# A change to a kernel

A Trainium2 kernel in Tile for eight cores. Each change is traced through the code before it is run; then its result is given, and at the end why.

## The inputs

From the reference program:

~~~python
D_MODEL = 2048
BATCH = 1
SEQ = 256
DEPTH = 2
GRID_W = 64
CTX_LEN = 256
HEAD_DIM = 128
A_Q_HEADS = 8
A_KV_HEADS = 2
B_Q_HEADS = 8
B_KV_HEADS = 2
WINDOW = 128
ATTN_BLOCK = 128
ROPE_THETA = 10000.0
AXIS_DIM = HEAD_DIM // 2
Q_WIDTH = (A_Q_HEADS + B_Q_HEADS) * HEAD_DIM
KV_WIDTH = (A_KV_HEADS + B_KV_HEADS) * HEAD_DIM
ATTN_IN_WIDTH = Q_WIDTH + 2 * KV_WIDTH
HYENA_ORDER = 2
HYENA_IN_WIDTH = (HYENA_ORDER + 1) * D_MODEL
SHORT_CONV = 3
FILTER_EMB = 33
FILTER_HIDDEN = 64
DECAY_TARGET = 1e-2
FAST_DECAY_PCT = 0.3
SLOW_DECAY_PCT = 1.5
MAX_DECAY = math.log(DECAY_TARGET) / FAST_DECAY_PCT
MIN_DECAY = math.log(DECAY_TARGET) / SLOW_DECAY_PCT
D_FF = 4 * D_MODEL
N_MOD = 6
N_ATTN_LAYERS = (DEPTH + 1) // 2
N_HYENA_LAYERS = DEPTH // 2
EPS = 1e-6
kernel_name = 'hybrid_swa_axial_hyena_dit_block'
~~~

## The kernel

This version passes the check below. Parts that the changes do not touch are left out, as marked.

~~~python
import contextlib
import math
import ml_dtypes
import numpy as np
import concourse.bass as bass
from concourse import mybir
BF = mybir.dt.bfloat16
F32 = mybir.dt.float32
HF = mybir.dt.float16
ALU = mybir.AluOpType
ACTF = mybir.ActivationFunctionType
AX = mybir.AxisListType
# ... lines 13 to 31 left out
def _hf(a):
    return np.ascontiguousarray(np.asarray(a, np.float32)).astype(np.float16)
def _tables():
    t = {}
    i = np.arange(128)
    per = np.zeros((8, 128, 258), np.float32)
    m0 = np.where(i[None, :] <= i[:, None], 0.0, NEG)
    m1 = np.where(i[:, None] <= i[None, :], 0.0, NEG)
    for r in range(8):
        f = 1.0 if r >= 4 else 0.0
        if r < 4:
            per[r, :, 0:128] = m0
            per[r, :, 128:256] = m1
        per[r, :, 256] = f
        per[r, :, 257] = 1.0 - f
    t["per"] = _bf(per)
    tok = np.arange(256, dtype=np.float32)
    row, col = np.floor(tok / 64), tok % 64
    inv = (10000.0 ** (-np.arange(0, 64, 2, dtype=np.float32) / 64)).astype(np.float32)
    ar, ac = row[:, None] * inv[None], col[:, None] * inv[None]
# ... lines 52 to 58 stand in the diff
    fw = np.concatenate([np.cos(ph), np.sin(ph)], 1)
    t["fw"] = _hf(fw.reshape(2, 128, 384).transpose(1, 0, 2))
    ph = om[:, None] * (n[None] + 128)
    iv = np.concatenate([np.cos(ph), np.sin(ph)], 0) / 192
    t["iv"] = _hf(iv.reshape(4, 96, 256).transpose(1, 0, 2))
    lt = np.linspace(0.0, 1.0, 256).astype(np.float32)[:, None]
    w = (2.0 * np.pi * np.arange(256, dtype=np.float32)[:, None] / 256).astype(np.float32)
    fr = np.linspace(1e-4, 15, 16).astype(np.float32)[None]
    feats = np.concatenate([lt, np.cos(fr * w), -np.sin(fr * w)], 1)
# ... lines 68 to 75 left out
def kernel(tc, ins, outs):
    nc = tc.nc
    V, S, G, PE = nc.vector, nc.scalar, nc.gpsimd, nc.tensor
    tb = {k: nc.inline_tensor(v, name="tb_" + k) for k, v in _tables().items()}
    pid = nc.partition_id()
    kvid = pid // 2
    with contextlib.ExitStack() as es:
        cp = es.enter_context(tc.sbuf_pool(name="const", bufs=1))
# ... lines 84 to 105 stand in the diff
            t = wtile([128, a, b])
            wload(t[:], src3)
            return t
        def psum(tag, shape):
            return ps.tile(list(shape), F32, name=tag, tag=tag, bufs={"acc": 4, "mm": 2, "sm": 2}[tag])
        _n = [0]
        def tmp(shape, dt, tag, bufs=2):
            _n[0] += 1
            return wk.tile(list(shape), dt, name=f"{tag}_{_n[0]}", tag=tag, bufs=bufs)
        def mod_w_chunks(l, j):
            src = ins["mod_w"][l, :, bass.ds(pid * 256 + j * 2048, 256)].rearrange("(p k) c -> p k c", k=16)
            return [wchunk(src[:, h * 8 : h * 8 + 8, :], 8, 256) for h in range(2)]
        def half_chunks(ap):
            v = ap.rearrange("(r h p) c -> h p r c", h=2, p=128)
            return [wchunk(v[h], 8, 256) for h in range(2)]
        def w1_chunks(l):
            v = ins["mlp_w1"][l].rearrange("(r h p) c -> h p r c", h=2, p=128)
            return [[wchunk(v[h, :, 2 * i : 2 * i + 2, :], 2, 1024) for i in range(4)] for h in range(2)]
        def w2_chunks(l):
# ... lines 125 to 131 stand in the diff
        prow = cp.tile([64, 256], BF, name="prow")
        V.memset(prow[:], 0.0)
        def six(ap, n):
            return ap.rearrange("(j c) -> j c", j=n)
        S.dma_start(out=prow[0:6, :], in_=six(ins["mod_b"][0, :], 6)[:, bass.ds(pid * 256, 256)])
# ... lines 137 to 150 stand in the diff
            t = wtile([128, 8, 2, 128])
            for q in range(2):
                src = wi[:, bass.ds(kvid * 128 + 2048 + q * 512, 128)]
# ... lines 154 to 180 stand in the diff
        V.memset(onesb[:], 1.0)
        mhalf = cp.tile([128, 4], F32, name="mhalf")
        V.memset(mhalf[:], -0.5)
        def rsqrt(out, ss, scale):
            n = out.shape[-1]
            a = tmp([128, 4], F32, "rsq_a")
            V.tensor_scalar(a[:, 0:n], ss, scale, EPS, op0=ALU.mult, op1=ALU.add)
            G.tensor_tensor(out, a[:, 0:n], mhalf[:, 0:n], op=ALU.pow)
# ... lines 189 to 194 left out
        prmT = cp.tile([128, 2, 64], F32, name="prmT")
# ... lines 196 to 201 left out
        def do_mod(l, j, n=1):
# ... lines 203 to 214 left out
            bias = prmT[:, :, l * 6 + j : l * 6 + j + 1]
            if n == 2:
                bias = bias.to_broadcast([128, 2, 2])
            V.tensor_tensor(m[:, :, 0:n], pm[:, :, 0:n], bias, op=ALU.add)
            mods[l, j] = m
        def exchange(dst, src, pattern, kind, stream):
            with tc.collective(replica_groups=RG, shared_outs=[dst[:]], sems=1, stream=stream) as cc:
# ... lines 222 to 231 stand in the diff
        e0 = cp.tile([128, 2, 2, 2], F32, name="e0")
        t1 = tmp([128, 2, 2], F32, "t1")
        V.tensor_scalar(t1[:], mods[0, 1][:], 1.0, None, op0=ALU.add)
        V.tensor_tensor(e0[:, 0], t1[:], prmT[:, :, 12:13].to_broadcast([128, 2, 2]), op=ALU.mult)
        V.tensor_copy(e0[:, 1], mods[0, 0][:])
        e0r = cp.tile([128, 8, 8], F32, name="e0r")
# ... lines 238 to 254 stand in the diff
        G.tensor_scalar(nf[:], ff[:, 0:1], -NEG, 0.0, op0=ALU.mult, op1=ALU.add)
        G.tensor_scalar(nf1[:], ff[:, 1:2], -1.0, 0.0, op0=ALU.mult, op1=ALU.add)
        G.tensor_scalar(nsink[:], snk[:], nf1[:, 0:1], nf[:, 0:1], op0=ALU.mult, op1=ALU.add)
# ... lines 258 to 283 stand in the diff
                hT[s, h] = wtile([128, 8, 256], HF)
            for h in range(2):
                for r in range(8):
                    c = (r * 2 + h) * 128
                    pt = psum("mm" if r % 2 else "sm", (128, 256))
                    for t in range(2):
                        PE.matmul(
# ... lines 291 to 308 left out
        def sqsum(out, in_):
            j = tmp([128, 128], BF, "sqj")
            S.activation(j[:], in_, ACTF.Square, accum_out=out)
        def rblend(out, ss):
            rsqrt(out, ss, 1.0 / 128)
            V.tensor_scalar(out, out, ff[:, 0:1], ff[:, 1:2], op0=ALU.mult, op1=ALU.add)
        make_h(1)
        for t in range(2):
            pt = psum("acc", (128, 256))
            kv_mm(pt[:], 1, t)
            kss = tmp([128, 1], F32, "kss")
            sqsum(kss[:], pt[:, 0:128])
            S.activation(vv[:, 2 + t, :], pt[:, 128:256], ACTF.Copy)
# ... lines 322 to 332 stand in the diff
            pf = pt[:].rearrange("p h a b c -> p h (a b c)")
            kv_mm(pf[:, 2:4, :].rearrange("p h d -> p (h d)"), 0, t)
            for h in range(2):
                for r in range(8):
                    PE.matmul(
                        pf[:, 0:2, :].rearrange("p h d -> p (h d)"),
                        hT[0, h][:, r, t * 128 : t * 128 + 128],
                        wq[h][:, r, :],
# ... lines 341 to 425 stand in the diff
            for t in range(2):
                PE.matmul(
                    pt[:, t * 128 : t * 128 + 128], xown[:, t, h * 128 : h * 128 + 128], ident[:], start=True, stop=True
# ... lines 429 to 438 stand in the diff
            a = cp.tile([128, 2, 1], F32, name=f"A{l}{j}")
            V.tensor_scalar(a[:], mods[l, j][:, :, 0:1], 1.0, None, op0=ALU.add)
            V.tensor_tensor(a[:], a[:], prmT[:, :, gcol : gcol + 1], op=ALU.mult)
            return a
        def send_shift(l, j):
            snd = cp.tile([128, 2], BF, name=f"shs{l}{j}")
            V.tensor_copy(snd[:], mods[l, j][:, :, 0])
            rv = cp.tile([128, 8, 2], BF, name=f"shr{l}{j}")
            gather(rv, snd[:], f"sh{l}{j}")
            return rv
        class XSend:
            def __init__(self, i, A):
                self.i, self.A = i, A
                self.rv = [None, None]
                self.sq = tmp([128, 2, 256], BF, "xsq")
            def half(self, h, pt, g):
                V.scalar_tensor_tensor(xT[:, h, :], pt, g[:, h, 0:1], xT[:, h, :], op0=ALU.mult, op1=ALU.add)
                snd = tmp([128, 256], BF, "xsnd")
# ... lines 457 to 463 stand in the diff
                    for h in range(2):
                        PE.matmul(
                            pss[:, t : t + 1],
                            self.sq[:, h, t * 128 : t * 128 + 128],
                            onesb[:],
# ... lines 469 to 480 left out
                for t in range(2):
                    rb = tmp([128, 128], F32, "rbb")
# ... lines 483 to 486 left out
        def out_proj(w, rv, g, xs):
            pts = [psum("mm", (128, 256)) for _ in range(2)]
# ... lines 489 to 514 left out
        def bc2(rsb):
            return rsb[:].unsqueeze(1).to_broadcast([128, 2, 256])
        def proj(accs, w_of, n_tiles, rv, hs):
            for n in range(n_tiles):
                for r in range(8):
                    PE.matmul(
                        accs[n // 2][:, n % 2, :],
                        w_of(hs, r, n),
                        rv[hs][:, r, :],
                        start=(n % 2 == 0 and hs == 0 and r == 0),
                        stop=(hs == 1 and r == 7),
                    )
        def mlp_up(w1, xs, shr, l):
# ... lines 528 to 542 stand in the diff
                    S.activation(u[:, n % 2], t[:, n % 2], ACTF.Relu, bias=b1[:, n : n + 1])
                eng = V if q == 3 else G
                eng.tensor_tensor(hid[:, 2 * q : 2 * q + 2, :], u[:], u[:], op=ALU.mult)
            return hid
        def mlp_down(w2, hid, i, after_first):
            res = []
            def reduce(rv):
                pt = psum("sm", (128, 256))
# ... lines 551 to 553 left out
            for h in range(2):
                snd = tmp([128, 8, 256], BF, "ysnd")
                for q in range(4):
                    pt = psum("mm", (128, 2, 256))
# ... lines 558 to 561 left out
                    if q % 2:
                        V.tensor_copy(snd[:, 2 * q : 2 * q + 2, :], pt[:])
                    else:
                        S.activation(snd[:, 2 * q : 2 * q + 2, :], pt[:], ACTF.Copy)
                    if h == 1 and q == 2:
                        after_first(lambda: reduce(res[0]))
                rv = recv(i, h)
                exchange(rv, snd[:], "R p S f -> S p R f", "rearrange", f"e{i}{h}")
# ... lines 570 to 580 stand in the diff
        hv = ins["hy_w_in"][0]
        hw = {}
        for j in (2, 0, 1):
            hw[j] = half_chunks(hv[:, bass.ds(pid * 256 + j * 2048, 256)])
        hid = mlp_up(w1, xs, sh03, 0)
# ... lines 586 to 589 left out
        xs = XSend(4, Acol(1, 13, 1))
        red1 = mlp_down(w2, hid, 3, lambda red: xs.half(0, red()[:], mods[0, 5]))
        JS = (2, 0, 1)
        def hw_of(hs, r, n):
            return hw[JS[n // 2]][hs][:, r, (n % 2) * 128 : (n % 2) * 128 + 128]
        accs = [psum("acc", (128, 2, 256)) for _ in range(3)]
        proj(accs, hw_of, 6, xs.rv, 0)
        xs.half(1, red1()[:], mods[0, 5])
# ... lines 598 to 694 stand in the diff
        w1 = w1_chunks(1)
# ... lines 696 to 726 stand in the diff
            for n in (2 * q, 2 * q + 1):
                for r in range(8):
                    PE.matmul(accs[q][:, n % 2, :], hw_of(1, r, n), xs.rv[1][:, r, :], start=False, stop=(r == 7 and n % 2 == 1))
        class Conv:
            def __init__(self, z, o, h, gate):
                self.z, self.o, self.h, self.gate = z, o, h, gate
            def fwd(self):
                z, o, h = self.z, self.o, self.h
                p1 = psum("sm", (128, 2, 128))
# ... lines 736 to 738 left out
                V.tensor_copy(zt[:], p1[:])
                p2 = psum("mm", (96, 4, 128))
                for g in range(4):
                    for t in range(2):
                        PE.matmul(p2[:, g, :], fw[:, t, g * 96 : g * 96 + 96], zt[:, t, :], start=(t == 0), stop=(t == 1))
                X = tmp([96, 4, 128], BF, "X")
                S.activation(X[:], p2[:], ACTF.Copy)
# ... lines 746 to 767 stand in the diff
        c1 = [Conv(us[2, h], 0, h, lambda h: us[0, h]) for h in range(2)]
        proj2(1)
# ... lines 770 to 779 left out
        for h in range(2):
            z2 = c2[h].inv()
            rv = recv(5, h)
# ... lines 783 to 791 left out
        xs = XSend(6, Acol(1, 15, 4))
# ... lines 793 to 836 left out
~~~

## The check

Each version is built for the chip and then run in the instruction-level simulator with its race detector on. The run must end, and the outputs must be finite and agree with the reference within bounds. A version can fail by a data race, a semaphore race, a deadlock, NaN or inf, wrong values, a read of memory that it has not written, or a refusal by the build. The simulator fills memory that was never written with NaN and refuses most reads of bytes that still belong to an earlier tile. Tile gives a tile its slot at its first write; tiles of one tag take their slots in the order in which the code first writes them, while other ready work may be reordered; a deadlock over slots is found when the kernel is built. The race detector takes semaphore waits and drains, with what follows from them, as order. Queue order serves between TensorE's matmuls and transposes, except in the row-tile case below; on another engine it does not order a compute instruction's write after an earlier compute instruction's read, whatever the distance. It also counts as data races, when nothing orders them, two engines on one PSUM bank and 32-partition quadrant, reads included; two matmuls from different row tiles of one tiling mode into one bank and quadrant; and two Pool instructions in which different Q7 cores both read or both write the same 16 partitions, the cores being counted from each operand's start partition. A wait on an engine's compute instruction covers its earlier compute instructions. Most reads of SBUF or PSUM bytes last written under another tensor's name are refused, padding included.

## Change 1, to the kernel above

~~~diff
--- before.py
+++ after.py
@@ -52,7 +52,7 @@
     cos = np.concatenate([np.cos(ar), np.cos(ar), np.cos(ac), np.cos(ac)], 1)
     sin = np.concatenate([-np.sin(ar), np.sin(ar), -np.sin(ac), np.sin(ac)], 1)
     cs = np.stack([cos, sin], 1).reshape(2, 128, 2, 128).transpose(1, 0, 2, 3)
-    t["rope"] = np.ascontiguousarray(cs.astype(np.float32))
+    t["rope"] = _hf(cs)
     n = np.arange(256, dtype=np.float64)
     om = 2 * np.pi * (np.arange(192) + 0.5) / 384
     ph = n[:, None] * om[None]
@@ -84,22 +84,21 @@
         wp = es.enter_context(tc.sbuf_pool(name="wts", bufs=1))
         wk = es.enter_context(tc.sbuf_pool(name="work", bufs=1))
         ps = es.enter_context(tc.psum_pool(name="ps", bufs=1))
-        NW = 21
+        NW = 24
         DEPTH = 3
         wn = [0]
         wdma = []
+        gates = []
+        SYNC = mybir.DependencyInfo(mybir.DependencyClass.Sync, mybir.DependencyReason.DATA)
         def wtile(shape, dt=BF):
             wn[0] += 1
             return wp.tile(list(shape), dt, name=f"w{wn[0]}", tag="w", bufs=NW)
         def wload(dst, src):
             d = nc.sync.dma_start(out=dst, in_=src)
             if len(wdma) >= DEPTH:
-                tc.add_manual_dep(
-                    d.ins,
-                    wdma[-DEPTH].ins.name,
-                    mybir.DependencyInfo(mybir.DependencyClass.Sync, mybir.DependencyReason.DATA),
-                    reason="weight stream depth",
-                )
+                tc.add_manual_dep(d.ins, wdma[-DEPTH].ins.name, SYNC, reason="weight stream depth")
+            while gates:
+                tc.add_manual_dep(d.ins, gates.pop().ins.name, SYNC, reason="exchange before weights")
             wdma.append(d)
             return d
         def wchunk(src3, a, b):
@@ -125,7 +124,6 @@
             v = ins["mlp_w2"][l].rearrange("(k p) c -> k p c", p=128)
             return [wchunk(v[i].unsqueeze(1), 1, 2048) for i in range(8)]
         ident = cp.tile([128, 128], BF, name="ident")
-        S.dma_start(out=ident[:], in_=tb["identb"][:, :])
         crow = cp.tile([128, 2, 16], BF, name="crow")
         S.dma_start(out=crow[:, 0, :], in_=ins["c"][0, :].rearrange("(p k) -> p k", k=16))
         S.dma_start(out=crow[:, 1, :], in_=ins["c_ctx"][:].rearrange("(p k) -> p k", k=16))
@@ -137,14 +135,24 @@
         S.dma_start(out=prow[6:12, :], in_=six(ins["mod_b"][1, :], 6)[:, bass.ds(pid * 256, 256)])
         S.dma_start(out=prow[12:14, :], in_=ins["norm_mix_g"][:, :])
         S.dma_start(out=prow[14:16, :], in_=ins["norm_mlp_g"][:, :])
-        wm = {}
-        wm[0, 1] = mod_w_chunks(0, 1)
-        wm[0, 0] = mod_w_chunks(0, 0)
-        xin = {}
-        for s, nm in ((1, "ctx"), (0, "x")):
+        S.dma_start(out=ident[:], in_=tb["identb"][:, :])
+        wm, xin = {}, {}
+        def x_load(s, nm):
             for t in range(2):
                 xin[s, t] = wtile([128, 2048])
                 wload(xin[s, t][:], ins[nm][0, t * 128 : t * 128 + 128, :])
+        ld = nc.sync.dma_start
+        x_load(1, "ctx")
+        wm[0, 1] = mod_w_chunks(0, 1)
+        wm[0, 0] = mod_w_chunks(0, 0)
+        per = cp.tile([128, 258], BF, name="per")
+        ld(out=per[:], in_=tb["per"][bass.ds(pid, 1), :, :].rearrange("o p c -> (o p) c"))
+        rope = cp.tile([128, 2, 2, 128], HF, name="rope")
+        ld(out=rope[:], in_=tb["rope"][:, :, :, :])
+        gqk = cp.tile([128, 2, 128], BF, name="gqk")
+        ld(out=gqk[:, 0, :], in_=ins["attn_q_norm"][0:1, :].to_broadcast([128, 128]))
+        ld(out=gqk[:, 1, :], in_=ins["attn_k_norm"][0:1, :].to_broadcast([128, 128]))
+        x_load(0, "x")
         wkv, wq = [], []
         wi = ins["attn_w_in"][0]
         for h in range(2):
@@ -154,27 +162,8 @@
                 wload(t[:, :, q, :], src.rearrange("(r h p) c -> h p r c", h=2, p=128)[h])
             wkv.append(t)
         wq = half_chunks(wi[:, bass.ds(pid * 256, 256)])
-        S.dma_start(out=prow[16:19, :], in_=six(ins["hy_b_in"][0, :], 3)[:, bass.ds(pid * 256, 256)])
-        for k in range(3):
-            S.dma_start(
-                out=prow[19 + 3 * k : 22 + 3 * k, :], in_=six(ins["hy_conv_w"][0, k, :], 3)[:, bass.ds(pid * 256, 256)]
-            )
-        S.dma_start(out=prow[28:31, :], in_=six(ins["hy_conv_b"][0, :], 3)[:, bass.ds(pid * 256, 256)])
-        S.dma_start(out=prow[31:33, :], in_=ins["hy_skip"][0])
-        S.dma_start(out=prow[33:34, :], in_=ins["hy_b_out"][:, :])
-        S.dma_start(out=prow[34:35, :], in_=ins["final_g"][:].unsqueeze(0))
-        per = cp.tile([128, 258], BF, name="per")
-        S.dma_start(out=per[:], in_=tb["per"][bass.ds(pid, 1), :, :].rearrange("o p c -> (o p) c"))
-        rope = cp.tile([128, 2, 2, 128], F32, name="rope")
-        S.dma_start(out=rope[:], in_=tb["rope"][:, :, :, :])
-        gqk = cp.tile([128, 2, 128], BF, name="gqk")
-        S.dma_start(out=gqk[:, 0, :], in_=ins["attn_q_norm"][0:1, :].to_broadcast([128, 128]))
-        S.dma_start(out=gqk[:, 1, :], in_=ins["attn_k_norm"][0:1, :].to_broadcast([128, 128]))
         snk = cp.tile([128, 2], BF, name="snk")
-        S.dma_start(out=snk[:], in_=ins["attn_sink"][0:1, :].to_broadcast([128, 2]))
-        xown = wk.tile([128, 2, 256], BF, name="xown", tag="xsq", bufs=2)
-        for t in range(2):
-            S.dma_start(out=xown[:, t, :], in_=ins["x"][0, t * 128 : t * 128 + 128, bass.ds(pid * 256, 256)])
+        ld(out=snk[:], in_=ins["attn_sink"][0:1, :].to_broadcast([128, 2]))
         onesf = cp.tile([128, 128], F32, name="onesf")
         V.memset(onesf[:], 1.0)
         onesb = cp.tile([128, 1], BF, name="onesb")
@@ -222,10 +211,11 @@
                 (rv,) = cc.sems
                 inc = cc.remote_dma_broadcast_einops(dst[:], src, remote_sem=rv, **{kind: pattern})
                 cc.wait_inc(rv, inc, acquire=[dst[:]])
+                return cc.last_trigger
         def gather(dst, src, stream):
-            exchange(dst, src, "R p f -> S p R f", "repeat", stream)
+            return exchange(dst, src, "R p f -> S p R f", "repeat", stream)
         def recv(i, h):
-            return wk.tile([128, 8, 256], BF, name=f"recv{i}{h}", tag=f"recv{i % 3}{h}", bufs=1)
+            return wk.tile([128, 8, 256], BF, name=f"recv{i}{h}", tag=f"recv{i % 2}{h}", bufs=1)
         param_cols(0, 16)
         do_mod(0, 1, 2)
         do_mod(0, 0, 2)
@@ -238,17 +228,27 @@
         gather(e0r, e0[:].rearrange("p a h s -> p (a h s)"), "e0")
         ff = cp.tile([128, 2], F32, name="ff")
         G.tensor_copy(ff[:], per[:, 256:258])
-        geff = cp.tile([128, 2, 2, 2, 32], F32, name="geff")
+        geff = cp.tile([128, 3, 2, 2, 32], HF, name="geff")
         gf = geff[:].rearrange("p q a b c -> p q (a b c)")
-        G.tensor_scalar(gf, gqk[:], ff[:, 0:1], ff[:, 1:2], op0=ALU.mult, op1=ALU.add)
-        G.tensor_scalar(gf[:, 0, :], gf[:, 0, :], 128.0**-0.5, 0.0, op0=ALU.mult, op1=ALU.add)
-        rt = cp.tile([128, 2, 2, 2, 2, 2, 32], F32, name="rt")
+        G.tensor_scalar(gf[:, 1:3], gqk[:], ff[:, 0:1], ff[:, 1:2], op0=ALU.mult, op1=ALU.add)
+        G.tensor_scalar(gf[:, 1, :], gf[:, 1, :], 128.0**-0.5, 0.0, op0=ALU.mult, op1=ALU.add)
+        G.tensor_copy(gf[:, 0, :], gf[:, 1, :])
+        rt = cp.tile([128, 2, 2, 3, 2, 2, 32], HF, name="rt")
         ropev = rope[:].rearrange("p t s (a b c) -> p t s a b c", a=2, b=2)
         for t in range(2):
-            for q in range(2):
-                G.tensor_tensor(rt[:, t, q, 0], geff[:, q], ropev[:, t, 0], op=ALU.mult)
-                for b in range(2):
-                    G.tensor_tensor(rt[:, t, q, 1, :, b], geff[:, q, :, 1 - b], ropev[:, t, 1, :, b], op=ALU.mult)
+            G.tensor_tensor(
+                rt[:, t, 0].rearrange("p q a b c -> p q (a b c)"),
+                gf,
+                rope[:, t, 0, :].unsqueeze(1).to_broadcast([128, 3, 128]),
+                op=ALU.mult,
+            )
+            for b in range(2):
+                G.tensor_tensor(
+                    rt[:, t, 1, :, :, b],
+                    geff[:, :, :, 1 - b],
+                    ropev[:, t, 1, :, b].unsqueeze(1).to_broadcast([128, 3, 2, 32]),
+                    op=ALU.mult,
+                )
         nsink = cp.tile([128, 2], F32, name="nsink")
         nf = cp.tile([128, 1], F32, name="nf")
         nf1 = cp.tile([128, 1], F32, name="nf1")
@@ -258,26 +258,25 @@
         kT = wk.tile([128, 512], HF, name="kT")
         qT = wk.tile([128, 2, 256], HF, name="qT")
         vv = wk.tile([128, 4, 128], BF, name="vv")
-        xss = cp.tile([128, 2, 2], F32, name="xss")
+        xss = cp.tile([128, 2, 2, 2], F32, name="xss")
         xrs = cp.tile([128, 2, 2], F32, name="xrs")
         hT = {}
         def make_h(s):
             xn = {}
             for t in range(2):
                 xn[t] = wtile([128, 2048], HF)
-                if t == 0:
-                    S.activation(xn[t][:], xin[s, t][:], ACTF.Square, accum_out=xss[:, s, t : t + 1])
-                else:
-                    V.scalar_tensor_tensor(
-                        xn[t][:],
-                        xin[s, t][:],
-                        1.0,
-                        xin[s, t][:],
-                        op0=ALU.mult,
-                        op1=ALU.mult,
-                        accum_out=xss[:, s, t : t + 1],
-                    )
-            rsqrt(xrs[:, s, :], xss[:, s, :], 1.0 / 2048)
+                S.activation(xn[t][:, 0:1024], xin[s, t][:, 0:1024], ACTF.Square, accum_out=xss[:, s, 0, t : t + 1])
+                V.scalar_tensor_tensor(
+                    xn[t][:, 1024:2048],
+                    xin[s, t][:, 1024:2048],
+                    1.0,
+                    xin[s, t][:, 1024:2048],
+                    op0=ALU.mult,
+                    op1=ALU.mult,
+                    accum_out=xss[:, s, 1, t : t + 1],
+                )
+            V.tensor_tensor(xss[:, s, 0, :], xss[:, s, 0, :], xss[:, s, 1, :], op=ALU.add)
+            rsqrt(xrs[:, s, :], xss[:, s, 0, :], 1.0 / 2048)
             for t in range(2):
                 V.tensor_scalar(xn[t][:], xin[s, t][:], xrs[:, s, t : t + 1], None, op0=ALU.mult)
             for h in range(2):
@@ -322,11 +321,49 @@
             rk = tmp([128, 1], F32, "rk")
             rblend(rk[:], kss[:])
             kn = tmp([128, 128], HF, "kn")
-            V.scalar_tensor_tensor(kn[:], pt[:, 0:128], rk[:, 0:1], gf[:, 1, :], op0=ALU.mult, op1=ALU.mult)
+            V.scalar_tensor_tensor(kn[:], pt[:, 0:128], rk[:, 0:1], gf[:, 2, :], op0=ALU.mult, op1=ALU.mult)
             p2 = psum("sm", (128, 128))
             PE.matmul(p2[:], kn[:], ident[:], start=True, stop=True)
             V.tensor_copy(kT[:, 256 + t * 128 : 384 + t * 128], p2[:])
         make_h(0)
+        for j in (2, 4, 3):
+            wm[0, j] = mod_w_chunks(0, j)
+        ld(out=prow[16:19, :], in_=six(ins["hy_b_in"][0, :], 3)[:, bass.ds(pid * 256, 256)])
+        for k in range(3):
+            ld(
+                out=prow[19 + 3 * k : 22 + 3 * k, :], in_=six(ins["hy_conv_w"][0, k, :], 3)[:, bass.ds(pid * 256, 256)]
+            )
+        ld(out=prow[28:31, :], in_=six(ins["hy_conv_b"][0, :], 3)[:, bass.ds(pid * 256, 256)])
+        ld(out=prow[31:33, :], in_=ins["hy_skip"][0])
+        ld(out=prow[33:34, :], in_=ins["hy_b_out"][:, :])
+        ld(out=prow[34:35, :], in_=ins["final_g"][:].unsqueeze(0))
+        xown = wk.tile([128, 2, 256], BF, name="xown", tag="xsq", bufs=2)
+        for t in range(2):
+            ld(out=xown[:, t, :], in_=ins["x"][0, t * 128 : t * 128 + 128, bass.ds(pid * 256, 256)])
+        wo = half_chunks(ins["attn_w_out"][0])
+        identf = cp.tile([128, 128], F32, name="identf")
+        ld(out=identf[:], in_=tb["identf"][:, :])
+        noffs = cp.tile([128, 2], F32, name="noffs")
+        ld(out=noffs[:], in_=tb["noffs"][:, :])
+        delta = tmp([128, 256], F32, "f_delta", 1)
+        ld(out=delta[:], in_=tb["delta"][bass.ds(pid, 1), :].to_broadcast([128, 256]))
+        feats = tmp([33, 256], F32, "f_feats", 1)
+        ld(out=feats[:], in_=tb["feats"][:, :])
+        fprow = cp.tile([4, 64], BF, name="fprow")
+        for k, nm in enumerate(("hy_f_b1", "hy_f_freq1", "hy_f_b2", "hy_f_freq2")):
+            ld(out=fprow[k : k + 1, :], in_=ins[nm][0:1, :])
+        fw1 = cp.tile([33, 64], BF, name="fw1")
+        ld(out=fw1[:], in_=ins["hy_f_w1"][0])
+        fw2 = cp.tile([64, 64], BF, name="fw2")
+        ld(out=fw2[:], in_=ins["hy_f_w2"][0])
+        fw3 = tmp([64, 2, 256], BF, "f_w3", 1)
+        ld(
+            out=fw3[:],
+            in_=ins["hy_f_w3"][0].rearrange("k (o c) -> k o c", o=2)[:, :, bass.ds(pid * 256, 256)],
+        )
+        w1 = w1_chunks(0)
+        fw = cp.tile([128, 2, 384], HF, name="fw")
+        ld(out=fw[:], in_=tb["fw"][:, :, :])
         nrq, rqs = {}, {}
         for t in range(2):
             pt = psum("acc", (128, 4, 2, 2, 32))
@@ -341,85 +378,84 @@
                         start=(h == 0 and r == 0),
                         stop=(h == 1 and r == 7),
                     )
-            kss = tmp([128, 1], F32, "kss")
-            sqsum(kss[:], pf[:, 2, :])
-            qss = tmp([128, 2], F32, "qss")
-            for h in range(2):
-                sqsum(qss[:, h : h + 1], pf[:, h, :])
+            qk = tmp([128, 3, 2, 2, 32], HF, "qk")
+            qkf = qk[:].rearrange("p h a b c -> p h (a b c)")
+            S.activation(qkf, pf[:, 0:3, :], ACTF.Copy)
+            ssq = tmp([128, 3], F32, "ssq")
+            for h in (2, 0, 1):
+                sqsum(ssq[:, h : h + 1], pf[:, h, :])
             S.activation(vv[:, t, :], pf[:, 3, :], ACTF.Copy)
-            rk = tmp([128, 1], F32, "rk")
-            rblend(rk[:], kss[:])
-            dk = tmp([128, 128], HF, "dk")
-            V.tensor_scalar(dk[:], ident[:], rk[:, 0:1], None, op0=ALU.mult)
-            rqs[t] = tmp([128, 2], F32, "rq")
-            rblend(rqs[t][:], qss[:])
-            nrq[t] = tmp([128, 2], F32, "nrq")
-            V.tensor_scalar(nrq[t][:], rqs[t][:], -1.0, None, op0=ALU.mult)
-            ra = tmp([128, 3, 128], F32, "ra")
-            rb = tmp([128, 3, 2, 2, 32], F32, "rb")
-            rtf = rt[:].rearrange("p t q s a b c -> p t q s (a b c)")
-            V.tensor_tensor(ra[:, 2], pf[:, 2, :], rtf[:, t, 1, 0], op=ALU.mult)
+            rqs[t] = tmp([128, 3], F32, "rq")
+            rblend(rqs[t][:], ssq[:])
+            ra = tmp([128, 3, 128], HF, "ra")
+            rb = tmp([128, 3, 2, 2, 32], HF, "rb")
+            V.tensor_tensor(ra[:], qkf, rt[:, t, 0].rearrange("p q a b c -> p q (a b c)"), op=ALU.mult)
             for b in range(2):
-                V.tensor_tensor(rb[:, 2, :, b, :], pt[:, 2, :, 1 - b, :], rt[:, t, 1, 1, :, b, :], op=ALU.mult)
-            V.tensor_tensor(ra[:, 0:2], pf[:, 0:2, :], rtf[:, t, 0, 0].unsqueeze(1).to_broadcast([128, 2, 128]), op=ALU.mult)
-            for b in range(2):
-                V.tensor_tensor(
-                    rb[:, 0:2, :, b, :],
-                    pt[:, 0:2, :, 1 - b, :],
-                    rt[:, t, 0, 1, :, b, :].unsqueeze(1).to_broadcast([128, 2, 2, 32]),
-                    op=ALU.mult,
-                )
+                V.tensor_tensor(rb[:, :, :, b], qk[:, :, :, 1 - b], rt[:, t, 1, :, :, b], op=ALU.mult)
             qr = tmp([128, 3, 128], HF, "qr")
             V.tensor_tensor(qr[:], ra[:], rb[:].rearrange("p h a b c -> p h (a b c)"), op=ALU.add)
+            dk = tmp([128, 128], HF, "dk")
+            V.tensor_scalar(dk[:], ident[:], rqs[t][:, 2:3], None, op0=ALU.mult)
+            nrq[t] = tmp([128, 2], F32, "nrq")
+            V.tensor_scalar(nrq[t][:], rqs[t][:, 0:2], -1.0, None, op0=ALU.mult)
             p2 = psum("sm", (128, 3, 128))
             for h in range(3):
                 PE.matmul(p2[:, h, :], qr[:, h, :], dk[:] if h == 2 else ident[:], start=True, stop=True)
             V.tensor_copy(qT[:, :, t * 128 : t * 128 + 128], p2[:, 0:2, :])
             S.activation(kT[:, t * 128 : t * 128 + 128], p2[:, 2, :], ACTF.Copy)
-        orecv = []
-        for h in range(2):
-            st = tmp([128, 2, 8], F32, "st")
-            pT = tmp([128, 4, 256], BF, "pT")
-            pts, prs = {}, {}
-            for t in range(2):
-                pt = pts[t] = psum("mm", (128, 512))
-                PE.matmul(pt[:], qT[:, h, t * 128 : t * 128 + 128], kT[:], start=True, stop=False)
-                o = (1 - t) * 128
-                PE.matmul(pt[:, o : o + 128], ident[:], per[:, t * 128 : t * 128 + 128], start=False, stop=True)
-            for t in range(2):
-                V.tensor_reduce(st[:, t, 0:1], pts[t][:], axis=AX.X, op=ALU.max)
-                V.tensor_scalar(
-                    st[:, t, 1:2], st[:, t, 0:1], nrq[t][:, h : h + 1], nsink[:, h : h + 1], op0=ALU.mult, op1=ALU.min
-                )
-            for t in range(2):
-                prs[t] = tmp([128, 512], BF, "pr")
-                S.activation(
-                    prs[t][:], pts[t][:], ACTF.Exp, bias=st[:, t, 1:2], scale=rqs[t][:, h : h + 1], accum_out=st[:, t, 2:3]
-                )
-            V.tensor_tensor(
-                st[:, :, 3:4], st[:, :, 1:2], nsink[:, h : h + 1].unsqueeze(1).to_broadcast([128, 2, 1]), op=ALU.subtract
+        orecv, pts, prs, sts, pTs = [], {}, {}, {}, {}
+        def score(h, t):
+            pt = pts[h, t] = psum("acc", (128, 512))
+            PE.matmul(pt[:], qT[:, h, t * 128 : t * 128 + 128], kT[:], start=True, stop=False)
+            o = (1 - t) * 128
+            PE.matmul(pt[:, o : o + 128], ident[:], per[:, t * 128 : t * 128 + 128], start=False, stop=True)
+        def soft(h, t):
+            st = sts[h, t] = tmp([128, 8], F32, "st", 4)
+            V.tensor_reduce(st[:, 0:1], pts[h, t][:], axis=AX.X, op=ALU.max)
+            V.tensor_scalar(
+                st[:, 1:2], st[:, 0:1], nrq[t][:, h : h + 1], nsink[:, h : h + 1], op0=ALU.mult, op1=ALU.min
             )
-            S.activation(st[:, :, 4:5], st[:, :, 3:4], ACTF.Exp)
-            for t in range(2):
-                V.tensor_tensor(st[:, t, 5:6], st[:, t, 2:3], st[:, t, 4:5], op=ALU.add)
-                V.reciprocal(st[:, t, 6:7], st[:, t, 5:6])
-                dg = tmp([128, 128], BF, "dg")
-                V.tensor_scalar(dg[:], ident[:], st[:, t, 6:7], None, op0=ALU.mult)
-                p2 = psum("sm", (128, 4, 128))
-                for kt in range(4):
-                    PE.matmul(p2[:, kt, :], prs[t][:, kt * 128 : kt * 128 + 128], dg[:], start=True, stop=True)
-                if t:
-                    V.tensor_copy(pT[:, :, t * 128 : t * 128 + 128], p2[:])
-                else:
-                    S.activation(pT[:, :, t * 128 : t * 128 + 128], p2[:], ACTF.Copy)
-            po = psum("acc", (128, 256))
+            pr = prs[h, t] = tmp([128, 512], BF, "pr", 4)
+            S.activation(
+                pr[:], pts[h, t][:], ACTF.Exp, bias=st[:, 1:2], scale=rqs[t][:, h : h + 1], accum_out=st[:, 2:3]
+            )
+            S.activation(st[:, 4:5], nsink[:, h : h + 1], ACTF.Exp, scale=-1.0, bias=st[:, 1:2])
+        def turn(h, t):
+            st, pr = sts[h, t], prs[h, t]
+            if t == 0:
+                pTs[h] = tmp([128, 4, 256], BF, "pT")
+            V.tensor_tensor(st[:, 5:6], st[:, 2:3], st[:, 4:5], op=ALU.add)
+            V.reciprocal(st[:, 6:7], st[:, 5:6])
+            dg = tmp([128, 128], BF, "dg")
+            V.tensor_scalar(dg[:], ident[:], st[:, 6:7], None, op0=ALU.mult)
+            p2 = psum("sm", (128, 4, 128))
             for kt in range(4):
-                PE.matmul(po[:], vv[:, kt, :], pT[:, kt, :], start=(kt == 0), stop=(kt == 3))
+                PE.matmul(p2[:, kt, :], pr[:, kt * 128 : kt * 128 + 128], dg[:], start=True, stop=True)
+            if t:
+                V.tensor_copy(pTs[h][:, :, t * 128 : t * 128 + 128], p2[:])
+            else:
+                S.activation(pTs[h][:, :, t * 128 : t * 128 + 128], p2[:], ACTF.Copy)
+        def weigh(h):
+            po = psum("mm", (128, 256))
+            for kt in range(4):
+                PE.matmul(po[:], vv[:, kt, :], pTs[h][:, kt, :], start=(kt == 0), stop=(kt == 3))
             osend = tmp([128, 256], BF, "osend")
             V.tensor_copy(osend[:], po[:])
             rv = recv(1, h)
-            gather(rv, osend[:], f"e1{h}")
+            trig = gather(rv, osend[:], f"e1{h}")
             orecv.append(rv)
+            return trig
+        for h in range(2):
+            for t in range(2):
+                score(h, t)
+        for h in range(2):
+            for t in range(2):
+                soft(h, t)
+        for h in range(2):
+            for t in range(2):
+                turn(h, t)
+            trig = weigh(h)
+        gates.append(trig)
         xT = cp.tile([128, 2, 256], F32, name="xT")
         for h in range(2):
             pt = psum("sm", (128, 256))
@@ -429,10 +465,6 @@
                 )
             V.tensor_copy(xT[:, h, :], pt[:])
         param_cols(16, 35)
-        wo = half_chunks(ins["attn_w_out"][0])
-        for j in (2, 4, 3):
-            wm[0, j] = mod_w_chunks(0, j)
-        w1 = w1_chunks(0)
         for j in (2, 4, 3):
             do_mod(0, j)
         def Acol(l, gcol, j):
@@ -457,7 +489,7 @@
                 V.tensor_scalar(snd[:], xT[:, h, :], self.A[:, h, 0:1], None, op0=ALU.mult)
                 S.activation(self.sq[:, h, :], xT[:, h, :], ACTF.Square)
                 self.rv[h] = recv(self.i, h)
-                gather(self.rv[h], snd[:], f"e{self.i}{h}")
+                self.trig = gather(self.rv[h], snd[:], f"e{self.i}{h}")
             def norms(self):
                 pss = psum("sm", (128, 2))
                 for t in range(2):
@@ -528,15 +560,15 @@
             def w_of(hs, r, n):
                 return w1[hs][r // 2][:, r % 2, n * 128 : n * 128 + 128]
             accs = [psum("acc", (128, 2, 256)) for _ in range(4)]
-            proj(accs, w_of, 8, xs.rv, 0)
             b1 = cp.tile([128, 8], F32, name=f"b1{l}")
             col_bias(w_of, 8, shr, b1)
+            proj(accs, w_of, 8, xs.rv, 0)
             hid = tmp([128, 8, 256], BF, "hid", 1)
             for q in range(4):
                 for n in (2 * q, 2 * q + 1):
                     for r in range(8):
                         PE.matmul(accs[q][:, n % 2, :], w_of(1, r, n), xs.rv[1][:, r, :], start=False, stop=(r == 7 and n % 2 == 1))
-                t = tmp([128, 2, 256], F32, "mt")
+                t = tmp([128, 2, 256], F32, "hu")
                 V.tensor_tensor(t[:], accs[q][:], bc2(xs.rsb), op=ALU.mult)
                 u = tmp([128, 2, 256], BF, "mu")
                 for n in (2 * q, 2 * q + 1):
@@ -570,11 +602,89 @@
                 res.append(rv)
             return lambda: reduce(res[1])
         sh03 = send_shift(0, 3)
-        identf = cp.tile([128, 128], F32, name="identf")
-        S.dma_start(out=identf[:], in_=tb["identf"][:, :])
         xs = XSend(2, Acol(0, 14, 4))
+        fpT = cp.tile([64, 4], F32, name="fpT")
+        pf = psum("sm", (64, 4))
+        PE.matmul(pf[:], fprow[:], ident[0:4, 0:4], start=True, stop=True)
+        V.tensor_copy(fpT[:], pf[:])
+        fw1f = cp.tile([33, 64], F32, name="fw1f")
+        G.tensor_copy(fw1f[:], fw1[:])
+        fw2f = cp.tile([64, 64], F32, name="fw2f")
+        G.tensor_copy(fw2f[:], fw2[:])
+        MAGIC = 12582912.0
+        def sin_layer(out, pt, c):
+            u = tmp([64, 256], F32, "f_su", 1)
+            V.tensor_scalar(u[:], pt, fpT[:, c : c + 1], fpT[:, c + 1 : c + 2], op0=ALU.add, op1=ALU.mult)
+            n = tmp([64, 256], F32, "f_sn", 1)
+            V.tensor_scalar(n[:], u[:], 1.0 / (2 * math.pi), MAGIC, op0=ALU.mult, op1=ALU.add)
+            V.tensor_scalar(n[:], n[:], -MAGIC, None, op0=ALU.add)
+            V.scalar_tensor_tensor(u[:], n[:], -2 * math.pi, u[:], op0=ALU.mult, op1=ALU.add)
+            V.tensor_scalar(u[:], u[:], math.pi, -math.pi, op0=ALU.min, op1=ALU.max)
+            S.activation(out, u[:], ACTF.Sin)
+        decay = tmp([128, 2, 256], F32, "pT")
+        for t in range(2):
+            S.activation(decay[:, t, :], delta[:], ACTF.Exp, scale=noffs[:, t : t + 1])
+        p1 = psum("sm", (64, 256))
+        PE.matmul(p1[:], fw1f[:], feats[:], start=True, stop=True)
+        hid1 = tmp([64, 256], F32, "f_hid1", 1)
+        sin_layer(hid1[:], p1[:], 0)
+        p1 = psum("sm", (64, 256))
+        PE.matmul(p1[:], fw2f[:], hid1[:], start=True, stop=True)
+        hid2 = tmp([64, 256], BF, "f_hid2", 1)
+        sin_layer(hid2[:], p1[:], 2)
         out_proj(wo, orecv, mods[0, 2], xs)
+        gates.append(xs.trig)
+        hf = tmp([128, 2, 2, 256], BF, "P")
+        hsq = tmp([128, 2, 2, 256], BF, "P")
+        for t in range(2):
+            p1 = psum("sm", (128, 2, 256))
+            PE.matmul(
+                p1[:].rearrange("p o c -> p (o c)"),
+                hid2[:, t * 128 : t * 128 + 128],
+                fw3[:].rearrange("p o c -> p (o c)"),
+                start=True,
+                stop=True,
+            )
+            V.tensor_tensor(hf[:, t], p1[:], decay[:, t, :].unsqueeze(1).to_broadcast([128, 2, 256]), op=ALU.mult)
+            G.tensor_tensor(hsq[:, t], hf[:, t], hf[:, t], op=ALU.mult)
+        pn = psum("sm", (128, 4))
+        for o in range(2):
+            for h in range(2):
+                for t in range(2):
+                    PE.matmul(
+                        pn[:, o * 2 + h : o * 2 + h + 1],
+                        hsq[:, t, o, h * 128 : h * 128 + 128],
+                        onesb[:],
+                        start=(t == 0),
+                        stop=(t == 1),
+                    )
+        hn = cp.tile([128, 4], F32, name="hn")
+        rsqrt(hn[:], pn[:], 1.0)
+        hrn = cp.tile([128, 4], F32, name="hrn")
+        V.reciprocal(hrn[:], hn[:])
+        dsk = cp.tile([128, 4, 128], BF, name="dsk")
+        for o in range(2):
+            for h in range(2):
+                k = o * 2 + h
+                V.tensor_tensor(hrn[:, k : k + 1], hrn[:, k : k + 1], prmT[:, h, 31 + o : 32 + o], op=ALU.mult)
+                V.tensor_scalar(dsk[:, k, :], ident[:], hrn[:, k : k + 1], None, op0=ALU.mult)
+        Hf = cp.tile([96, 2, 4, 256], BF, name="Hf")
+        Hn = cp.tile([96, 2, 2, 256], BF, name="Hn")
+        for o in range(2):
+            for g2 in range(2):
+                p1 = psum("sm", (96, 2, 256))
+                for g in range(2):
+                    gg = g2 * 2 + g
+                    for t in range(2):
+                        PE.matmul(
+                            p1[:, g, :], fw[:, t, gg * 96 : gg * 96 + 96], hf[:, t, o, :], start=(t == 0), stop=(t == 1)
+                        )
+                V.tensor_copy(Hf[:, o, 2 * g2 : 2 * g2 + 2, :], p1[:])
+                if g2:
+                    S.activation(Hn[:, o], p1[:], ACTF.Copy, scale=-1.0)
         w2 = w2_chunks(0)
+        iv = cp.tile([96, 4, 256], HF, name="iv")
+        ld(out=iv[:], in_=tb["iv"][:, :, :])
         wm[0, 5] = mod_w_chunks(0, 5)
         for j in (1, 0):
             wm[1, j] = mod_w_chunks(1, j)
@@ -598,97 +708,6 @@
         xs.norms()
         b6 = cp.tile([128, 6], F32, name="b6")
         col_bias(hw_of, 6, sh10, b6)
-        fw = cp.tile([128, 2, 384], HF, name="fw")
-        S.dma_start(out=fw[:], in_=tb["fw"][:, :, :])
-        iv = cp.tile([96, 4, 256], HF, name="iv")
-        S.dma_start(out=iv[:], in_=tb["iv"][:, :, :])
-        feats = tmp([33, 256], F32, "f_feats", 1)
-        S.dma_start(out=feats[:], in_=tb["feats"][:, :])
-        noffs = cp.tile([128, 2], F32, name="noffs")
-        S.dma_start(out=noffs[:], in_=tb["noffs"][:, :])
-        delta = tmp([128, 256], F32, "f_delta", 1)
-        S.dma_start(out=delta[:], in_=tb["delta"][bass.ds(pid, 1), :].to_broadcast([128, 256]))
-        fprow = cp.tile([4, 64], BF, name="fprow")
-        for k, nm in enumerate(("hy_f_b1", "hy_f_freq1", "hy_f_b2", "hy_f_freq2")):
-            S.dma_start(out=fprow[k : k + 1, :], in_=ins[nm][0:1, :])
-        fw1 = cp.tile([33, 64], BF, name="fw1")
-        S.dma_start(out=fw1[:], in_=ins["hy_f_w1"][0])
-        fw2 = cp.tile([64, 64], BF, name="fw2")
-        S.dma_start(out=fw2[:], in_=ins["hy_f_w2"][0])
-        fw3 = tmp([64, 2, 256], BF, "f_w3", 1)
-        S.dma_start(
-            out=fw3[:],
-            in_=ins["hy_f_w3"][0].rearrange("k (o c) -> k o c", o=2)[:, :, bass.ds(pid * 256, 256)],
-        )
-        fpT = cp.tile([64, 4], F32, name="fpT")
-        pf = psum("sm", (64, 4))
-        PE.matmul(pf[:], fprow[:], ident[0:4, 0:4], start=True, stop=True)
-        V.tensor_copy(fpT[:], pf[:])
-        fw1f = cp.tile([33, 64], F32, name="fw1f")
-        G.tensor_copy(fw1f[:], fw1[:])
-        fw2f = cp.tile([64, 64], F32, name="fw2f")
-        G.tensor_copy(fw2f[:], fw2[:])
-        MAGIC = 12582912.0
-        def sin_layer(out, pt, c):
-            u = tmp([64, 256], F32, "f_su", 1)
-            V.tensor_scalar(u[:], pt, fpT[:, c : c + 1], fpT[:, c + 1 : c + 2], op0=ALU.add, op1=ALU.mult)
-            n = tmp([64, 256], F32, "f_sn", 1)
-            V.tensor_scalar(n[:], u[:], 1.0 / (2 * math.pi), MAGIC, op0=ALU.mult, op1=ALU.add)
-            V.tensor_scalar(n[:], n[:], -MAGIC, None, op0=ALU.add)
-            V.scalar_tensor_tensor(u[:], n[:], -2 * math.pi, u[:], op0=ALU.mult, op1=ALU.add)
-            V.tensor_scalar(u[:], u[:], math.pi, -math.pi, op0=ALU.min, op1=ALU.max)
-            S.activation(out, u[:], ACTF.Sin)
-        decay = tmp([128, 2, 256], F32, "f_decay", 1)
-        for t in range(2):
-            S.activation(decay[:, t, :], delta[:], ACTF.Exp, scale=noffs[:, t : t + 1])
-        p1 = psum("sm", (64, 256))
-        PE.matmul(p1[:], fw1f[:], feats[:], start=True, stop=True)
-        hid1 = tmp([64, 256], F32, "f_hid1", 1)
-        sin_layer(hid1[:], p1[:], 0)
-        p1 = psum("sm", (64, 256))
-        PE.matmul(p1[:], fw2f[:], hid1[:], start=True, stop=True)
-        hid2 = tmp([64, 256], BF, "f_hid2", 1)
-        sin_layer(hid2[:], p1[:], 2)
-        hf = tmp([128, 2, 2, 256], BF, "f_hf", 1)
-        hsq = tmp([128, 2, 2, 256], BF, "f_hsq", 1)
-        for t in range(2):
-            p1 = psum("sm", (128, 2, 256))
-            PE.matmul(
-                p1[:].rearrange("p o c -> p (o c)"),
-                hid2[:, t * 128 : t * 128 + 128],
-                fw3[:].rearrange("p o c -> p (o c)"),
-                start=True,
-                stop=True,
-            )
-            V.tensor_tensor(hf[:, t], p1[:], decay[:, t, :].unsqueeze(1).to_broadcast([128, 2, 256]), op=ALU.mult)
-            G.tensor_tensor(hsq[:, t], hf[:, t], hf[:, t], op=ALU.mult)
-        pn = psum("sm", (128, 4))
-        for o in range(2):
-            for h in range(2):
-                for t in range(2):
-                    PE.matmul(
-                        pn[:, o * 2 + h : o * 2 + h + 1],
-                        hsq[:, t, o, h * 128 : h * 128 + 128],
-                        onesb[:],
-                        start=(t == 0),
-                        stop=(t == 1),
-                    )
-        hn = cp.tile([128, 4], F32, name="hn")
-        rsqrt(hn[:], pn[:], 1.0)
-        Hf = cp.tile([96, 2, 4, 256], BF, name="Hf")
-        Hn = cp.tile([96, 2, 2, 256], BF, name="Hn")
-        for o in range(2):
-            for g2 in range(2):
-                p1 = psum("sm", (96, 2, 256))
-                for g in range(2):
-                    gg = g2 * 2 + g
-                    for t in range(2):
-                        PE.matmul(
-                            p1[:, g, :], fw[:, t, gg * 96 : gg * 96 + 96], hf[:, t, o, :], start=(t == 0), stop=(t == 1)
-                        )
-                V.tensor_copy(Hf[:, o, 2 * g2 : 2 * g2 + 2, :], p1[:])
-                if g2:
-                    S.activation(Hn[:, o], p1[:], ACTF.Copy, scale=-1.0)
         hwo = half_chunks(ins["hy_w_out"][0])
         for j in (2, 4, 3):
             wm[1, j] = mod_w_chunks(1, j)
@@ -696,31 +715,31 @@
         w2 = w2_chunks(1)
         wm[1, 5] = mod_w_chunks(1, 5)
         us = {}
+        wsum = cp.tile([128, 2, 3], F32, name="wsum")
+        G.tensor_tensor(wsum[:], prmT[:, :, 19:22], prmT[:, :, 22:25], op=ALU.add)
+        G.tensor_tensor(wsum[:], wsum[:], prmT[:, :, 25:28], op=ALU.add)
         def u_finish(q):
             j = JS[q]
             b = tmp([128, 2], F32, "mb")
             V.tensor_tensor(b[:], b6[:, 2 * q : 2 * q + 2], prmT[:, :, 16 + j], op=ALU.add)
-            t = tmp([128, 2, 256], F32, "mt")
-            V.tensor_tensor(t[:], accs[q][:], bc2(xs.rsb), op=ALU.mult)
-            for h in range(2):
-                u = tmp([128, 258], F32, "hu")
-                G.memset(u[:, 0:1], 0.0)
-                G.memset(u[:, 257:258], 0.0)
-                S.activation(u[:, 1:257], t[:, h], ACTF.Identity, bias=b[:, h : h + 1])
+            t = tmp([128, 2, 258], F32, "hu")
+            G.tensor_scalar(t[:, :, 0], b[:], -1.0, 0.0, op0=ALU.mult, op1=ALU.add)
+            G.tensor_scalar(t[:, :, 257], b[:], -1.0, 0.0, op0=ALU.mult, op1=ALU.add)
+            b2 = tmp([128, 2], F32, "mb2")
+            G.tensor_tensor(b2[:], b[:], wsum[:, :, j], op=ALU.mult)
+            G.tensor_tensor(b2[:], b2[:], prmT[:, :, 28 + j], op=ALU.add)
+            V.tensor_tensor(t[:, :, 1:257], accs[q][:], bc2(xs.rsb), op=ALU.mult)
+            for h in range(2):
                 acc = tmp([128, 256], F32, "hacc")
                 S.activation(
-                    acc[:],
-                    u[:, 1:257],
-                    ACTF.Identity,
-                    scale=prmT[:, h, 22 + j : 23 + j],
-                    bias=prmT[:, h, 28 + j : 29 + j],
+                    acc[:], t[:, h, 1:257], ACTF.Identity, scale=prmT[:, h, 22 + j : 23 + j], bias=b2[:, h : h + 1]
                 )
                 V.scalar_tensor_tensor(
-                    acc[:], u[:, 0:256], prmT[:, h, 19 + j : 20 + j], acc[:], op0=ALU.mult, op1=ALU.add
+                    acc[:], t[:, h, 0:256], prmT[:, h, 19 + j : 20 + j], acc[:], op0=ALU.mult, op1=ALU.add
                 )
                 o = wk.tile([128, 256], BF, name=f"u{j}{h}")
                 V.scalar_tensor_tensor(
-                    o[:], u[:, 2:258], prmT[:, h, 25 + j : 26 + j], acc[:], op0=ALU.mult, op1=ALU.add
+                    o[:], t[:, h, 2:258], prmT[:, h, 25 + j : 26 + j], acc[:], op0=ALU.mult, op1=ALU.add
                 )
                 us[j, h] = o
         def proj2(q):
@@ -746,22 +765,23 @@
                 hs = slice(h * 128, h * 128 + 128)
                 P = self.P = tmp([96, 4, 2, 128], BF, "P")
                 V.tensor_tensor(P[:, 0], X[:, 0:2], Hf[:, o, 0:2, hs], op=ALU.mult)
+                G.tensor_tensor(P[:, 2], X[:, 2:4], Hn[:, o, :, hs], op=ALU.mult)
                 V.tensor_tensor(P[:, 1], X[:, 0:2], Hf[:, o, 2:4, hs], op=ALU.mult)
-                V.tensor_tensor(P[:, 2], X[:, 2:4], Hn[:, o, :, hs], op=ALU.mult)
                 V.tensor_tensor(P[:, 3], X[:, 2:4], Hf[:, o, 0:2, hs], op=ALU.mult)
             def inv(self):
                 z, o, h = self.z, self.o, self.h
                 p1 = psum("sm", (128, 256))
+                k = o * 2 + h
+                PE.matmul(p1[:], dsk[:, k, :], z[:], start=True, stop=False)
                 n = 0
-                for a, base in ((0, 0), (1, 2), (2, 0), (3, 2)):
+                for a, base in ((0, 0), (1, 2), (3, 2), (2, 0)):
                     for g in range(2):
-                        PE.matmul(p1[:], self.P[:, a, g, :], iv[:, base + g, :], start=(n == 0), stop=(n == 7))
+                        PE.matmul(p1[:], self.P[:, a, g, :], iv[:, base + g, :], start=False, stop=(n == 7))
                         n += 1
-                y = tmp([128, 256], F32, "cy")
-                S.activation(y[:], p1[:], ACTF.Copy, scale=hn[:, o * 2 + h : o * 2 + h + 1])
-                V.scalar_tensor_tensor(y[:], z[:], prmT[:, h, 31 + o : 32 + o], y[:], op0=ALU.mult, op1=ALU.add)
                 zz = tmp([128, 256], BF, f"cz{o}{h}", 1)
-                V.tensor_tensor(zz[:], y[:], self.gate(h)[:], op=ALU.mult)
+                V.scalar_tensor_tensor(
+                    zz[:], p1[:], hn[:, k : k + 1], self.gate(h)[:], op0=ALU.mult, op1=ALU.mult
+                )
                 return zz
         proj2(0)
         u_finish(0)
~~~

### Trace

1. Hunks in order.
- `rope` table fp16. NW 21→24 on tag "w" (4 KiB each); `gates` list and `SYNC` dependency added to `wload`.
- `ident` load moved behind `prow` loads. ctx weights load first; `per`, `rope`, `gqk`, `snk` move to `nc.sync`.
- `exchange` returns `cc.last_trigger`; `recv` tags go from `i % 3` to `i % 2`.
- `geff` becomes [128,3,2,2,32] fp16, `rt` [128,2,2,3,2,2,32] fp16.
- `xss` gains a halves axis; both squares are split between S and V.
- Late loads, `xown`, `wo`, filter inputs, `w1`, `fw` are placed after `make_h(0)`.
- q/k stage copies PSUM to `qk`; the softmax is split into score/soft/turn/weigh.
- Filter work moves around `out_proj`; `hf`, `hsq` take tag "P", `decay` takes "pT"; `dsk` is new.
- `mlp_up`: `col_bias` before `proj`, tag "hu". `u_finish` folds the bias. Conv: one product goes to G, and the skip goes through `dsk`.

2. Space. Growth: w +12 KiB, `pr` +2, "hu" about +2, `qk` +1.5, `dsk` +1. Shrinkage: recv −8, "mt" −4 if unused elsewhere, `hf`/`hsq` −4, `decay` −2, `cy` −2, `ra`/`rb` −3, `rope`/`rt`/`geff` about −2.25. The net is negative by several KiB. PSUM tags stay at 4+2+2 banks.

3. Can the 24 "w" slots lock? First-write order: ctx 1-2, mod 3-6, x 7-8, wkv 9-10, wq 11-12, xn 13-14, hT1 15-16, xn 17-18, hT0 19-20, mods (2,4,3) 21-26, wo 27-28, w1 29-36. Before the q/k loop reads `wkv`, the tiles that can be released are 1-8, 13-18, which is 14. Tiles 9-12 and 19-36 remain: 22 slots, below 24. Thus `w1` is written without waiting for the later q/k matmuls. Next, w2 (8), wm05 (2), wm1 (4), hw (6) with w1 (8) make 28; the last four wait for `mlp_up` to release w1, and `mlp_up` needs no hw tile. Later hw 6 + hwo 2 + mods 6 + w1 8 = 22, two of w2 fit and the rest wait for the hw projections, whose `hw` tiles are already loaded and whose other operand, `xs.rv` from e4, needs none of the waiting tiles. No cycle.

4. Do the gates close a cycle? `gates.append(trig)` follows `weigh(1)`; no `wload` lies between it and `gates.append(xs.trig)`, so both are popped by the first load of `w2_chunks(0)`. That load waits for the e2 trigger. The trigger needs `wo`, `orecv`, `mods[0, 2]`, all from loads earlier on the sync queue. Every core sends e1 and e2 before its own w2. There is no back edge. The behaviour of `cc.last_trigger` is not printed; the name is taken as the builder's.

5. Does `recv{i % 2}` let a peer overwrite data still being read? Exchange 3 lands where exchange 1 lay. A core sends e3 only after `hid`, which needs both halves of e2 from every peer; a peer's halves of e2 are made from `out_proj` over `orecv`. So its e1 reads that feed both sends are over, presuming the omitted body of `out_proj` contracts both halves for each output, as its operand list suggests. Likewise e4 follows the e3 reduction and the e2 projection, e5 needs e4, whose sends consumed e3, and e6 needs e5, which follows the projections of e4. Locally, the new tile also waits for release of the old one.

6. Rope and norm shapes. `cs` is [p,t,s,d]; `_hf` keeps it. `gf[:, 1:3]` takes `gqk` (q,k), row 1 is scaled, row 0 copied from 1: q,q,k. `rt[:, t, 0]` is [128,3,128] against a cosine broadcast; for sine, output, `geff[:, :, :, 1 - b]` and the broadcast are all [128,3,2,32]. Every Pool operand starts at partition 0, so each core reads its own writes. `kn` now takes `gf[:, 2, :]`, which is k. Correct index.

7. q/k loop, t=0 and t=1. `S.activation(qkf, pf[:, 0:3, :], ACTF.Copy)` fills `qk` before V reads it; S alone reads that bank. `ssq` columns 0,1 are q, 2 is k; `rsqrt` uses n=3 of the four columns of `mhalf`. `dk` uses column 2, `nrq` columns 0:2. "rq" and "nrq" have two buffers for two trips. fp16 rounding here is about 2^-11, comparable with the `qr` cast that already existed.

8. `make_h`: is any `xss` element unwritten? S fills [s,0,t], V fills [s,1,t] for t=0,1; then V adds half 1 into half 0 and `rsqrt` reads half 0. The 1024-wide halves tile 2048. Tile places the semaphores for the S→V reads.

9. Softmax. Four "acc" tiles hold the scores (h,t), after the two q/k "acc" tiles release. `st` and `pr` have four buffers, matching four live pairs. Old sink term: exp(st1 − nsink); new: scale −1 on `nsink`, bias st1, identical. Column 3 is never read. `turn` fills `pTs[h]` halves before `weigh(h)`. `decay`, third on "pT", waits for `weigh(0)`, which is independent of it.

10. Filter moved. `fprow`, `fw1`, `fw2`, `fw3`, `feats`, `delta`, `noffs`, `fw` are all written by `ld` before the gate. `prow` rows 16-34 arrive before `param_cols(16, 35)`; the overwrite of the zeroed rows after `param_cols(0, 16)` is a tracked dependency. `xown` precedes the `xT` matmuls and the first `XSend`. `hf` and `hsq` (2048 bytes each) occupy the two "P" slots, and conv `P` (also 2048) waits for the Hf matmuls, which need no conv.

11. Skip through PE. `hrn` = skip/hn, `dsk` = diag(hrn); matmul gives z·skip/hn, the eight products add, and V multiplies by `hn` and the gate: (conv·hn + z·skip)·gate, as before. `pn` plus EPS is positive, so the reciprocal is finite. The first matmul has start=True over all 128×256, the eighth product stops. V has one PSUM tensor, legal under the Trainium skill's PSUM page. `P[:, 2]` on G is SBUF only, and uses different bytes from V's three.

12. `u_finish`. u = t + b inside and 0 outside, so padding t = −b is right at columns 0 and 257. Token 0: w0·(−b) + w1·t0 + w2·t1 + b·(w0+w1+w2) + bias = w1·u0 + w2·u1 + bias. A middle token gives all three terms and token 255 mirrors token 0. `wsum` sums columns 19:22, 22:25, 25:28, so index j matches. G reads `b`, an SBUF tile, never `accs`.

13. `col_bias` ahead of `proj` needs w1 and the shift gather, both issued earlier. "sm" is presumably its bank, its body being omitted; it does not use `accs` by its printed arguments.

14. No fault was found on the printed lines. The riskiest access is the remote write into `recv{i % 2}`, closed by `self.trig = gather(self.rv[h], snd[:], ...)`, whose data follow the reads of the previous exchange. Residual doubt lies in `cc.last_trigger` and the omitted bodies. The forecast is a pass.

Verdict before the run: it passes the check (chance of passing: 80 in 100).

### Result

The version passed the check.

## Why change 1 passed

A near version deadlocked:

~~~text
concourse.bass_interp.DeadlockException: Deadlock detected!
Tile recv30_1624 (needed by I-1626, InstRemoteDMABroadcastHostgenTriggerAnt from kernel.py::248) is waiting for a slot of tag 'recv10' of pool 'work' (bufs=1); all of that tag's slots are held by recv10_757.
Tile w29_345 (needed by I-346, InstActivation from kernel.py::306) is waiting for a slot of tag 'w' of pool 'wts' (bufs=24); all of that tag's slots are held by w10_150, w11_153, w12_155, w13_159, w14_161, w15_163, w16_165, w17_167, w18_169, w19_182, w1_124, w20_184, w21_205, w22_207, w23_209, w24_211, w25_213, w26_215, w27_217, w28_219, w2_126, w7_143, w8_145, w9_147.
[cut]
~~~

From that version to this one:

~~~diff
--- before.py
+++ after.py
@@ -165,42 +165,4 @@
         snk = cp.tile([128, 2], BF, name="snk")
         ld(out=snk[:], in_=ins["attn_sink"][0:1, :].to_broadcast([128, 2]))
-        for j in (2, 4, 3):
-            wm[0, j] = mod_w_chunks(0, j)
-        ld(out=prow[16:19, :], in_=six(ins["hy_b_in"][0, :], 3)[:, bass.ds(pid * 256, 256)])
-        for k in range(3):
-            ld(
-                out=prow[19 + 3 * k : 22 + 3 * k, :], in_=six(ins["hy_conv_w"][0, k, :], 3)[:, bass.ds(pid * 256, 256)]
-            )
-        ld(out=prow[28:31, :], in_=six(ins["hy_conv_b"][0, :], 3)[:, bass.ds(pid * 256, 256)])
-        ld(out=prow[31:33, :], in_=ins["hy_skip"][0])
-        ld(out=prow[33:34, :], in_=ins["hy_b_out"][:, :])
-        ld(out=prow[34:35, :], in_=ins["final_g"][:].unsqueeze(0))
-        xown = wk.tile([128, 2, 256], BF, name="xown", tag="xsq", bufs=2)
-        for t in range(2):
-            ld(out=xown[:, t, :], in_=ins["x"][0, t * 128 : t * 128 + 128, bass.ds(pid * 256, 256)])
-        wo = half_chunks(ins["attn_w_out"][0])
-        identf = cp.tile([128, 128], F32, name="identf")
-        ld(out=identf[:], in_=tb["identf"][:, :])
-        noffs = cp.tile([128, 2], F32, name="noffs")
-        ld(out=noffs[:], in_=tb["noffs"][:, :])
-        delta = tmp([128, 256], F32, "f_delta", 1)
-        ld(out=delta[:], in_=tb["delta"][bass.ds(pid, 1), :].to_broadcast([128, 256]))
-        feats = tmp([33, 256], F32, "f_feats", 1)
-        ld(out=feats[:], in_=tb["feats"][:, :])
-        fprow = cp.tile([4, 64], BF, name="fprow")
-        for k, nm in enumerate(("hy_f_b1", "hy_f_freq1", "hy_f_b2", "hy_f_freq2")):
-            ld(out=fprow[k : k + 1, :], in_=ins[nm][0:1, :])
-        fw1 = cp.tile([33, 64], BF, name="fw1")
-        ld(out=fw1[:], in_=ins["hy_f_w1"][0])
-        fw2 = cp.tile([64, 64], BF, name="fw2")
-        ld(out=fw2[:], in_=ins["hy_f_w2"][0])
-        fw3 = tmp([64, 2, 256], BF, "f_w3", 1)
-        ld(
-            out=fw3[:],
-            in_=ins["hy_f_w3"][0].rearrange("k (o c) -> k o c", o=2)[:, :, bass.ds(pid * 256, 256)],
-        )
-        w1 = w1_chunks(0)
-        fw = cp.tile([128, 2, 384], HF, name="fw")
-        ld(out=fw[:], in_=tb["fw"][:, :, :])
         onesf = cp.tile([128, 128], F32, name="onesf")
         V.memset(onesf[:], 1.0)
@@ -365,4 +327,42 @@
             V.tensor_copy(kT[:, 256 + t * 128 : 384 + t * 128], p2[:])
         make_h(0)
+        for j in (2, 4, 3):
+            wm[0, j] = mod_w_chunks(0, j)
+        ld(out=prow[16:19, :], in_=six(ins["hy_b_in"][0, :], 3)[:, bass.ds(pid * 256, 256)])
+        for k in range(3):
+            ld(
+                out=prow[19 + 3 * k : 22 + 3 * k, :], in_=six(ins["hy_conv_w"][0, k, :], 3)[:, bass.ds(pid * 256, 256)]
+            )
+        ld(out=prow[28:31, :], in_=six(ins["hy_conv_b"][0, :], 3)[:, bass.ds(pid * 256, 256)])
+        ld(out=prow[31:33, :], in_=ins["hy_skip"][0])
+        ld(out=prow[33:34, :], in_=ins["hy_b_out"][:, :])
+        ld(out=prow[34:35, :], in_=ins["final_g"][:].unsqueeze(0))
+        xown = wk.tile([128, 2, 256], BF, name="xown", tag="xsq", bufs=2)
+        for t in range(2):
+            ld(out=xown[:, t, :], in_=ins["x"][0, t * 128 : t * 128 + 128, bass.ds(pid * 256, 256)])
+        wo = half_chunks(ins["attn_w_out"][0])
+        identf = cp.tile([128, 128], F32, name="identf")
+        ld(out=identf[:], in_=tb["identf"][:, :])
+        noffs = cp.tile([128, 2], F32, name="noffs")
+        ld(out=noffs[:], in_=tb["noffs"][:, :])
+        delta = tmp([128, 256], F32, "f_delta", 1)
+        ld(out=delta[:], in_=tb["delta"][bass.ds(pid, 1), :].to_broadcast([128, 256]))
+        feats = tmp([33, 256], F32, "f_feats", 1)
+        ld(out=feats[:], in_=tb["feats"][:, :])
+        fprow = cp.tile([4, 64], BF, name="fprow")
+        for k, nm in enumerate(("hy_f_b1", "hy_f_freq1", "hy_f_b2", "hy_f_freq2")):
+            ld(out=fprow[k : k + 1, :], in_=ins[nm][0:1, :])
+        fw1 = cp.tile([33, 64], BF, name="fw1")
+        ld(out=fw1[:], in_=ins["hy_f_w1"][0])
+        fw2 = cp.tile([64, 64], BF, name="fw2")
+        ld(out=fw2[:], in_=ins["hy_f_w2"][0])
+        fw3 = tmp([64, 2, 256], BF, "f_w3", 1)
+        ld(
+            out=fw3[:],
+            in_=ins["hy_f_w3"][0].rearrange("k (o c) -> k o c", o=2)[:, :, bass.ds(pid * 256, 256)],
+        )
+        w1 = w1_chunks(0)
+        fw = cp.tile([128, 2, 384], HF, name="fw")
+        ld(out=fw[:], in_=tb["fw"][:, :, :])
         nrq, rqs = {}, {}
         for t in range(2):
~~~

The place most easily broken is the order of first writes on tag "w", which has 24 slots. Here `make_h(1)` and `make_h(0)` write `xn` and `hT` as tiles 13 to 20. The block beginning `wm[0, j] = mod_w_chunks(0, j)` comes only after `make_h(0)` and takes 21 to 36.

When those loads need slots, tiles 1 to 8 and 13 to 18 can all be released without the q/k loop. That leaves 9 to 12 and 19 to 36, which is 22 slots.

The near version has the same block right after the `snk` load, ahead of `make_h(1)`. There 13 to 18 were the mods, 19 and 20 `wo`, 21 to 28 `w1`, and `xn` became w29. The message lists as holders w1, w2 and w7 to w28, which is 24 tiles; only the four mod tiles w3 to w6 had left. w29, needed by an `InstActivation` (likely the `Square` in `make_h(1)`), could get no slot. w1 and w2 wait for that normalisation; `x` (w7 and w8), `wkv`, `wq` and the prefetched weights wait for work behind it.

The wait of recv30 on recv10 is likely downstream, since attention never finishes. The deciding rule, that a tag's tiles are first written in code order, comes from the stated check. The build found the near version's cycle, so no program of it reaches a chip.

The trace in hindsight. The forecast was right. Step 3 decided it: with `xn` and `hT` at 13 to 20, its count of 22 held slots is right, and the near message confirms the competing order. Its later 28 and 22 also recount correctly.

Step 4 is false in "all from loads earlier on the sync queue": `orecv` is filled by the e1 exchange from all cores, not by a load, and the `mod_b` rows of `prow` for the bias of `mods[0, 2]` are loaded by `S.dma_start`, not on the sync queue. The conclusion stands, because e1 is sent before any gated load.

Step 1 says "ctx weights load first", but `x_load(1, "ctx")` loads the input `ins["ctx"]`, which is no weight; nothing later rests on it.

Step 14 named `recv{i % 2}` as riskiest, whereas the near run broke on the "w" order.

The pass shows, for the simulator, that no fault comes from `cc.last_trigger` (step 4), `out_proj` (step 5) and `col_bias` (step 13), all resting on unseen lines; that the space of step 2 suffices is shown by the build. None of this settles how the kernel runs on the chip.

To carry over. When a prefetch block moves within one slot-limited tag, number the tiles by first write and check that those still held leave room for the scratch tiles whose work must release them.
